# A change to a kernel

A Trainium2 kernel in Tile. Each change is traced through the code before it is run; then its result is given, and at the end why.

## The inputs

From the reference program:

~~~python
D_MODEL = 2048
BATCH = 1
SEQ = 256
DEPTH = 1
HEAD_DIM = 128
ROPE_THETA = 10000.0
Q_BLOCK = 128
NEG_INF = -1e30
FOX_HEADS = 6
NSA_HEADS = 4
CMP_LEN = 32
CMP_STRIDE = 16
CMP_HIDDEN = 256
SLC_LEN = 64
SLC_TOPN = 16
WIN = 512
SLC_FORCE = 1e4
DSA_HEADS = 6
DSA_KV_RANK = 256
IDX_HEADS = 16
IDX_DIM = 64
IDX_TOPK_MAX = 256
D_FF = ((8 * D_MODEL + 3 * 256 - 1) // (3 * 256)) * 256
PLE_DIM = 256
ALPHA = (2 * DEPTH) ** 0.25
BETA = (8 * DEPTH) ** -0.25
IN_COLS = sum(w for _, w in SPLITS)
kernel_name = 'hybrid_fox_nsa_dsa_deepnorm'
_drawn_inputs = setup_inputs
def setup_inputs(seed: int = 0) -> dict:
    key = jax.random.key(seed)
    ks = jax.random.split(key, 24)
    L, D = DEPTH, D_MODEL
    cw = CMP_LEN * HEAD_DIM
    def nrm(k, shape, s):
        return jax.random.normal(k, shape, jnp.float32) * s
    return {
        'x': nrm(ks[0], (BATCH, SEQ, D), 1.0),
        'p': nrm(ks[1], (DEPTH, BATCH, SEQ, PLE_DIM), 1.0),
        'w_in': nrm(ks[2], (L, D, IN_COLS), D ** -0.5),
        'fox_f_bias': 3.0 + nrm(ks[3], (L, FOX_HEADS), 0.5),
        'nsa_pe_k': nrm(ks[4], (L, CMP_LEN, HEAD_DIM), 0.1),
        'nsa_pe_v': nrm(ks[5], (L, CMP_LEN, HEAD_DIM), 0.1),
        'nsa_cmp_k1': nrm(ks[6], (L, cw, CMP_HIDDEN), cw ** -0.5),
        'nsa_cmp_k2': nrm(ks[7], (L, CMP_HIDDEN, HEAD_DIM), CMP_HIDDEN ** -0.5),
        'nsa_cmp_v1': nrm(ks[8], (L, cw, CMP_HIDDEN), cw ** -0.5),
        'nsa_cmp_v2': nrm(ks[9], (L, CMP_HIDDEN, HEAD_DIM), CMP_HIDDEN ** -0.5),
        'dsa_kv_norm': 1.0 + nrm(ks[10], (L, DSA_KV_RANK), 0.02),
        'dsa_kv_up': nrm(ks[11], (L, DSA_KV_RANK, 2 * HEAD_DIM), DSA_KV_RANK ** -0.5),
        'w_br_fox': nrm(ks[12], (L, FOX_HEADS * HEAD_DIM, D), (FOX_HEADS * HEAD_DIM) ** -0.5),
        'w_br_nsa': nrm(ks[13], (L, NSA_HEADS * HEAD_DIM, D), (NSA_HEADS * HEAD_DIM) ** -0.5),
        'w_br_dsa': nrm(ks[14], (L, DSA_HEADS * HEAD_DIM, D), (DSA_HEADS * HEAD_DIM) ** -0.5),
        'w_out': nrm(ks[15], (L, D, D), BETA * D ** -0.5),
        'ln1_g': 1.0 + nrm(ks[16], (L, D), 0.02),
        'ln1_b': nrm(ks[17], (L, D), 0.02),
        'w_ffn_in': nrm(ks[18], (L, D, 2 * D_FF), BETA * D ** -0.5),
        'w_ffn_out': nrm(ks[19], (L, D_FF, D), BETA * D_FF ** -0.5),
        'ln2_g': 1.0 + nrm(ks[20], (L, D), 0.02),
        'ln2_b': nrm(ks[21], (L, D), 0.02),
        'w_ple_in': nrm(ks[22], (L, PLE_DIM, D), BETA * PLE_DIM ** -0.5),
        'w_ple_gate': nrm(ks[23], (L, D, D), D ** -0.5),
    }
def setup_inputs(seed=0):
    import zlib
    import numpy as np
    out = dict(_drawn_inputs(seed))
    spreads = {}
    factors = {'nsa_pe_k': 8.0,
     'nsa_pe_v': 7.818,
     'nsa_cmp_k1': 3.347,
     'nsa_cmp_k2': 3.238,
     'dsa_kv_norm': 8.0,
     'ln1_g': 8.341,
     'ln1_b': 8.123,
     'ln2_g': 8.657,
     'ln2_b': 8.327,
     'fox_f_bias': 3.867}
    for name, (base, spread) in spreads.items():
        noise = np.random.default_rng([zlib.crc32(name.encode()), seed]).standard_normal(out[name].shape)
        drawn = base * np.exp(spread * noise) if base else spread * noise
        out[name] = jnp.asarray(drawn.astype(out[name].dtype))
    for name, factor in factors.items():
        out[name] = (out[name] * factor).astype(out[name].dtype)
    return out
~~~

## The kernel

This version passes the check below. Parts that the changes do not touch are left out, as marked.

~~~python
import math
from contextlib import ExitStack, nullcontext
import numpy as np
import concourse.bass as bass
import concourse.tile as tile
from concourse import mybir
from concourse._compat import with_exitstack
F32 = mybir.dt.float32
F32R = mybir.dt.float32r
AF = mybir.ActivationFunctionType
ALU = mybir.AluOpType
P = 128
S = 256
DM = 2048
KT = DM // P
DFF = 5632
HD = 128
SCALE = HD ** -0.5
ALPHA = 2.0 ** 0.25
NEG = -1e30
BIG = 3e38
WIDTH, TICKS, YS, YC = 3, 3, 2, 3
LONG1, LONG2, LONG3 = 8, 4, 5
WARM = 9
BEFORE = 4
SEVEN_GATES = (1, 2, 4, 5, 6)
SEVEN, SEVEN_MORE, SEVEN_MIX, SEVEN_OUT = (2, 4, 6), (2, 4, 5, 6), (2, 4, 6), (2, 4, 7, 9, 12, 14, 16)
STAY, AHEAD = 2, 1
NCMP = 15
PSUM = bass.MemoryType.PSUM
_W = [
# ... lines 32 to 41 left out
def _cols(name, a=0, b=None):
    o, w = _OFF[name]
    return (o + a, o + (w if b is None else b))
CHUNKS = {
    "c1": [_cols("dsa_ckv"), _cols("nsa_kc"), _cols("idx_k"), _cols("idx_w"), _cols("fox_f"), _cols("nsa_g")],
# ... lines 47 to 55 left out
CONST = {}
def _const_array():
    parts, at = [], 0
    def add(name, a):
        nonlocal at
        full = np.zeros((P, a.shape[1]), np.float32)
        full[: a.shape[0]] = a
        CONST[name] = (at, a.shape[1])
        at += a.shape[1]
        parts.append(full)
    i = np.arange(P)
    causal = np.where(i[None, :] <= i[:, None], 0.0, NEG).astype(np.float32)
    def tables(dim):
        inv = np.float32(1.0) / (np.float32(10000.0) ** (np.arange(0, dim, 2, dtype=np.float32) / np.float32(dim)))
        ang = np.arange(S, dtype=np.float32)[:, None] * inv[None, :].astype(np.float32)
        return np.cos(ang).astype(np.float32), np.sin(ang).astype(np.float32)
# ... lines 72 to 79 left out
    for h in range(2):
        add(f"cos{h}", np.concatenate([c[h * P:(h + 1) * P]] * 2, 1))
        add(f"sin{h}", s[h * P:(h + 1) * P])
    CONST["second"] = (0, at)
    add("mask", np.concatenate([causal, np.zeros((P, P), np.float32), causal], 1))
    ends = np.arange(NCMP) * 16 + 31
# ... lines 86 to 94 left out
_CONSTS = _const_array()
@with_exitstack
def build(ctx: ExitStack, tc: tile.TileContext, A: dict):
    nc = tc.nc
    PE, DVE, ACT, POOL = nc.tensor, nc.vector, nc.scalar, nc.gpsimd
    keep = ctx.enter_context(tc.tile_pool(name="keep", bufs=1))
    wp = ctx.enter_context(tc.tile_pool(name="wp", bufs=4))
    k4 = ctx.enter_context(tc.tile_pool(name="k4", bufs=16))
    gp = ctx.enter_context(tc.tile_pool(name="gp", bufs=3))
    acc = ctx.enter_context(tc.tile_pool(name="acc", bufs=4, space=PSUM))
    scp = ctx.enter_context(tc.tile_pool(name="scp", bufs=4, space=PSUM))
    ident = keep.tile([P, P], F32, name="ident")
    def acc_tile():
        return acc.tile([P, 512], F32, name="acc")
    def sc_tile():
        return scp.tile([P, 512], F32, name="sc")
    split_last, loaded = [], [None, None]
    def halves(src, hi, lo):
        split_last[:] = [ACT.activation(hi, src, AF.Copy).ins, DVE.tensor_sub(lo, src, hi.bitcast(F32)).ins]
    def weight_group(src, nk, w, pool=None):
        raw = wp.tile([P, 1024], F32, name="raw", bufs=3)
        if pool is None:
            hi = wp.tile([P, 1024], F32R, name="whi")
            lo = wp.tile([P, 1024], F32R, name="wlo")
        elif callable(pool):
            hi, lo = pool()
        else:
            hi, lo = (pool.tile([P, 1024], F32R, name=f"w{x}4", tag="k4") for x in "hl")
        n = nk * w
        loaded[1] = nc.sync.dma_start(raw[:, :n].rearrange("p (k w) -> p k w", k=nk), src).ins
        halves(raw[:, :n], hi[:, :n], lo[:, :n])
        v = lambda t: t[:, :n].rearrange("p (k w) -> p k w", k=nk)
        return v(hi), v(lo)
    side, now, newest = [], [0], [None]
    def add(gen, *after):
        task = {"gen": gen, "after": after, "done": False, "at": 0}
        side.append(task)
        return task
    def tick():
        now[0] += 1
        active = [t for t in side if all(u["done"] for u in t["after"])][:WIDTH]
        for t in [t for t in active if t["at"] <= now[0]][:TICKS]:
            try:
                t["at"] = now[0] + (next(t["gen"]) or 1)
            except StopIteration:
                t["done"] = True
                side.remove(t)
    def on_the_side(gen):
        add(gen)["at"] = now[0] + next(gen)
    first = [None, 0]
    def behind():
        first[1] -= 1
        return tc.issue_after(first[0]) if first[0] is not None and first[1] < 0 else nullcontext()
    def gemm(src, X, kt, w, sizes=(), spare=(), between=None, parts=1, rider=None, bank=None):
        ps = [(bank or acc_tile)() for _ in range(1 + parts)]
        cols = [[(ps[0][:, :w], slice(0, w))], []]
        for i in range(parts):
            cols[1].append((ps[1 + i][:, :w // parts], slice(i * w // parts, (i + 1) * w // parts)))
        nk = 1
        while nk * 2 * w <= 1024 and nk < 8:
            nk *= 2
        rest, at = list(sizes), 0
        while at < kt:
            W = []
            sizes = rest.pop(0) if rest else [nk]
            many = len(sizes) > 4
            for g, n in enumerate(sizes):
                n = min(n, kt - at)
                pool = spare[g] if many and g < len(spare) else None
# ... lines 164 to 185 left out
    class Forms:
        def __init__(self, pool, other):
            self.t, self.later, self.pool, self.other = {}, {}, pool, other
        def put(self, p, X, pool=None, tag="k4"):
            t = (pool or self.pool).tile([P, 2, 4, P], F32R, name="xf", tag=tag)
            self.t[p] = t
            k = 2 * p % 4
            h, l = (t[:, k:k + 2, :].bitcast(F32) for t in X.t[p // 2])
            s = self.other.tile([P, 8, P], F32, name="xs", tag="k4")
            if p // 2 in X.raw:
                raw = X.raw[p // 2][:, k:k + 2, :]
            else:
                raw = s[:, 4:8, :].rearrange("p (k h) t -> p k (h t)", k=2)
                DVE.tensor_add(raw, h, l)
            a = [[raw[:, k, h * P:(h + 1) * P] for k in range(2)] for h in range(2)]
            DVE.tensor_add(s[:, 0, :], a[1][0], a[1][1])
            DVE.tensor_sub(s[:, 1, :], s[:, 0, :], a[0][0])
            DVE.tensor_sub(s[:, 2, :], a[1][0], a[0][0])
            DVE.tensor_sub(s[:, 3, :], a[0][1], s[:, 1, :])
            halves(s[:, 0:4, :], t[:, 0], t[:, 1])
        def __call__(self, p, j):
            return self.t[p][:, 0, j, :], self.t[p][:, 1, j, :]
    def pair_gemm(a, b, X, F, seven, kt, pool, banks, mid=None, out=None, slots=None, defer=False, long=0, spare=(),
                  between=None, riders={}, ahead=None, behind_=None, loads_behind=None):
        own, other = banks
        c = [[own() for _ in range(2)] for _ in range(2)]
        m = {}
        hs = [slice(0, P), slice(P, S)]
        np_, last = kt // 2, max(seven)
        def product(o, x, w, first=False, stop=False):
            (xh, xl), (h, l) = x, w
            PE.matmul(o, xh, h, start=first, stop=False)
            PE.matmul(o, xl, h, start=False, stop=False)
            PE.matmul(o, xh, l, start=False, stop=stop)
        def split(src, name, pool):
            n = src.shape[1]
            hi, lo = (pool.tile([P, 2, 512], F32R, name=f"w{name}{x}", tag="k4" if pool is slots else f"w{name}{x}")
                      for x in ("hi", "lo"))
            halves(src, hi[:, :n, :], lo[:, :n, :])
            return [(hi[:, i, :], lo[:, i, :]) for i in range(n)]
        def leave():
            t = [(out[j] if out else g_tile)() for j in range(2)]
            e = [[t[j][:, h, :] for j in range(2)] for h in range(2)]
            ACT.copy(e[0][0], m[1])
            DVE.tensor_add(e[0][1], e[0][0], m[6])
            DVE.tensor_add(e[1][0], e[0][1], m[7])
            DVE.tensor_add(e[1][1], e[1][0], m[5])
            DVE.tensor_add(e[0][1], e[0][1], m[5])
            return [[(mid or (lambda h, j, o: o))(h, j, e[h][j]) for j in range(2)] for h in range(2)]
        def load(p):
            if p == 0 and ahead:
                ra = rb = raw = None
            elif slots:
                rb, ra = (slots.tile([P, 2, 512], F32, name=f"raw{x}", tag="k4") for x in "ba")
                raw = None
            else:
                raw = pool.tile([P, 4, 512], F32, name="raw8", bufs=3)
                rb, ra = raw[:, 0:2, :], raw[:, 2:4, :]
            if rb is not None:
                with tc.issue_after(loads_behind) if loads_behind is not None else nullcontext():
                    nc.sync.dma_start(rb, b[:, 2 * p:2 * p + 2, :])
                    loaded[0] = nc.sync.dma_start(ra, a[:, 2 * p:2 * p + 2, :]).ins
            x = [[tuple(t[:, hs[h]] for t in X(2 * p + k)) for k in range(2)] for h in range(2)]
            for q in F.later.pop(p, [p + 1] if p + 1 in seven and p + 1 not in F.t else []):
                F.put(q, X)
            return ra, rb, raw, x
        def plain(p, h, x, w):
            for j in range(2):
                for k in range(2):
                    product(c[h][j], x[h][k], w[j][k], p == 0 and k == 0, p == np_ - 1 and k == 1)
        def finals(halves_=(0, 1)):
            for h in halves_:
                for j in range(2):
                    DVE.tensor_add(e[h][j], e[h][j], c[h][j])
            return e
        for p in range(np_ - long):
            ra, rb, raw, x = load(p)
            if p not in seven:
                w = ahead if p == 0 and ahead else [split(ra, "", wp), split(rb, "", wp)]
                if p == last + 1:
                    with tc.issue_after(split_last[0]), tc.issue_after(split_last[1]):
                        e = leave()
                newest[0] = w[1][1][1]
                for h in range(2):
                    plain(p, h, x, w)
                if p in riders:
                    riders[p]()
                tick()
                continue
            with tc.issue_after(behind_) if behind_ is not None and not m else nullcontext():
                t = [wp.tile([P, 1024], F32, name="raw", bufs=3).rearrange("p (k w) -> p k w", k=2) for _ in range(2)]
                if slots:
                    DVE.tensor_sub(t[0][:, 0, :], rb[:, 0, :], rb[:, 1, :])
                    DVE.tensor_sub(t[0][:, 1, :], rb[:, 0, :], ra[:, 0, :])
                else:
                    DVE.tensor_tensor(t[0], raw[:, 0:1, :].broadcast_to([P, 2, 512]), raw[:, 1:3, :], op=ALU.subtract)
                DVE.tensor_sub(t[1][:, 0, :], rb[:, 1, :], t[0][:, 1, :])
                DVE.tensor_sub(t[1][:, 1, :], ra[:, 1, :], t[1][:, 0, :])
                b11, b21 = split(ra, "", wp)
                b22, = split(rb[:, 1:2, :], "", wp)
                t3, t1 = split(t[0], "t", slots or pool)
                t2, t4 = split(t[1], "t", slots or pool)
            first, stop = not m, p == last
            for n in (1, 5, 6, 7):
                if first:
                    m[n] = other()
            product(m[1], x[0][0], b11, first, stop)
            product(c[0][0], x[0][1], b21)
            product(c[0][1], F(p, 3), b22)
            product(m[7], F(p, 2), t3, first, stop)
            product(m[5], F(p, 0), t1, first, stop)
            product(m[6], F(p, 1), t2, first, stop)
            product(c[1][0], x[1][1], t4)
            tick()
        if long:
            W = []
            for i, p in enumerate(range(np_ - long, np_)):
                ra, rb, _, x = load(p)
                name, q = spare[i - 2] if i >= 2 else ("", wp)
                W.append((p, x, [split(ra, name, q), split(rb, name, q)]))
            for h in range(2):
                for p, x, w in W:
# ... lines 308 to 310 left out
                if h == 0:
                    between()
            return e
        return finals if defer else finals()
    class Halves:
        raw = {}
        def __init__(self, *pools):
            self.t = []
            for pool in pools:
                self.add(pool)
        def add(self, pool):
            self.t.append(tuple(pool.tile([P, 4, S], F32R, name=f"k4{x}", tag="k4") for x in "hl"))
        def __call__(self, k):
            h, l = self.t[k // 4]
            return h[:, k % 4, :], l[:, k % 4, :]
        def put(self, k, n, half, src, hi_from=None):
            h, l = self.t[k // 4]
            c = slice(half * P, (half + 1) * P)
            halves(src, h[:, k % 4:k % 4 + n, c], l[:, k % 4:k % 4 + n, c])
    def to_dmajor(X, k0, src, half, raw=None, bank=None):
        tp = (bank or sc_tile)()
        for i in range(4):
            PE.transpose(tp[:, i * P:(i + 1) * P], src[:, i * P:(i + 1) * P], ident)
        tp = tp.rearrange("p (n t) -> p n t", n=4)
        if X is not None:
            X.put(k0, 4, half, tp)
        if raw is not None:
            raw(half, k0, tp)
    def g_tile():
        return gp.tile([P, 2, 512], F32, name="g", tag="g")
    def gates(n):
        G = {}
        for b, name in enumerate(("fox", "nsa")):
            ps = gemm(A["gate"][b * 4 + n], X, KT, 512)
            G[name] = g_tile()
            for h in range(2):
                ACT.activation(G[name][:, h, :], ps[h], AF.Sigmoid)
        return G
    with ExitStack() as at:
        ka = at.enter_context(tc.tile_pool(name="ka", bufs=7))
        cp = at.enter_context(tc.tile_pool(name="cp", bufs=1))
        tm = at.enter_context(tc.tile_pool(name="tm", bufs=2))
        sm = at.enter_context(tc.tile_pool(name="sm", bufs=4))
        ones = cp.tile([P, P], F32, name="ones")
        DVE.memset(ones, 1.0)
        pw = sc_tile()
        for _ in range(WARM):
            PE.matmul(pw[:, :P], ones, ones, start=True, stop=True)
        X = Halves(*[k4] * 4)
        x_at = [0]
        def load_x(k):
            while x_at[0] <= k:
                k0 = x_at[0]
                n = 1 if k0 < 2 else 2
                raw = tm.tile([P, 2, S], F32, name="ra", bufs=4)
                nc.sync.dma_start(raw[:, :n], A["xT"][:, k0:k0 + n, :])
                h, l = X.t[k0 // 4]
                b = slice(k0 % 4, k0 % 4 + n)
                halves(raw[:, :n], h[:, b, :], l[:, b, :])
                x_at[0] = k0 + n
        def X_first(k):
            load_x(k)
            return X(k)
        cst = cp.tile([P, _CONSTS.shape[1]], F32, name="cst")
        C = {n: cst[:, a:a + w] for n, (a, w) in CONST.items()}
        gkv = cp.tile([P, 256], F32, name="gkv")
        fbias = cp.tile([P, 6], F32, name="fbias")
        peT = cp.tile([P, 2, 32], F32, name="peT")
        kvup = cp.tile([P, 2, 256], F32, name="kvup")
        cmp2 = cp.tile([P, 2, 2, P], F32, name="cmp2")
        half_c = cp.tile([P, 2], F32, name="half_c")
        n1, n2 = CONST["first"][1], CONST["second"][1]
        def load(tile, src, part=None):
            t = tile if part is None else tile[:, part]
            corner = t
            while len(corner.shape) > 2:
                corner = corner[:, 0]
            POOL.tensor_copy(corner[:1, :1], newest[0].bitcast(F32)[:1, :1])
            nc.sync.dma_start(t, src if part is None else src[:, part])
        def load_first():
            load(cst, A["consts"], slice(0, n1))
            load(gkv, A["dsa_kv_norm"].partition_broadcast(P))
            load(fbias, A["fox_f_bias"].partition_broadcast(P))
            DVE.tensor_copy(ident, C["ident"])
            POOL.memset(half_c, -0.5)
        def load_rest():
            load(kvup, A["kvup"])
            yield
            load(cst, A["consts"], slice(n1, n2))
            yield 3
            load(cst, A["consts"], slice(n2, cst.shape[1]))
            yield 3
            load(peT, A["peT"])
            load(cmp2, A["cmp2"])
        def bc_heads(t, nh):
            return t.unsqueeze(1).broadcast_to([t.shape[0], nh, t.shape[1]])
        def rope(src, nh, d, cos, sin, out):
            n = src.shape[0]
            h = d // 2
            tb = tm.tile([P, 512], F32, name="rb", bufs=1)
            s3 = src.rearrange("p (n d) -> p n d", n=nh)
            o3 = out.rearrange("p (n d) -> p n d", n=nh)
            b3 = tb[:n, :nh * d].rearrange("p (n d) -> p n d", n=nh)
            DVE.tensor_tensor(o3, s3, bc_heads(cos, nh), op=ALU.mult)
            DVE.tensor_tensor(b3[:, :, :h], s3[:, :, h:], bc_heads(sin, nh), op=ALU.mult)
            DVE.tensor_tensor(b3[:, :, h:], s3[:, :, :h], bc_heads(sin, nh), op=ALU.mult)
            DVE.tensor_sub(o3[:, :, :h], o3[:, :, :h], b3[:, :, :h])
            DVE.tensor_add(o3[:, :, h:], o3[:, :, h:], b3[:, :, h:])
        def transposed(src, dst, copy=None):
            n = src.shape[1] // P
            tp = sc_tile()
            for i in range(n):
                PE.transpose(tp[:, i * P:(i + 1) * P], src[:, i * P:(i + 1) * P], ident)
            (copy or ACT.copy)(dst, tp[:, :n * P].rearrange("p (n t) -> p n t", n=n))
        def softmax(qT, kT, mask, gate, out):
# ... lines 426 to 428 left out
            p = tm.tile([P, 384], F32, name="p", bufs=3)
            nm = sm.tile([P, 2], F32, name="nm")
            rs = sm.tile([P, 2], F32, name="rs")
# ... lines 432 to 436 left out
            rr = sm.tile([P, 2], F32, name="rr")
# ... lines 438 to 447 left out
        def probs():
            return tm.tile([P, 384], F32, name="pT", bufs=4)
        def values(po, v, pT, start, stop):
            PE.matmul(po[:, 0:S], v(0), pT[:, 0:S], start=start, stop=False)
            PE.matmul(po[:, P:S], v(1), pT[:, S:384], start=False, stop=stop)
        def put_o(hl, po):
            halves(po[:, :S], *hl)
        def chunk(name, **kw):
            w = sum(b - a for a, b in CHUNKS[name])
            return gemm(A["att_" + name], kw.pop("x", X), KT, w, **kw)
        hs = [slice(0, P), slice(P, S)]
        nsT = ka.tile([P, 4, S], F32, name="nsT", tag="ka")
        dkT = ka.tile([P, 4, S], F32, name="dkT", tag="ka")
        vt = ka.tile([P, 2, 512], F32, name="vt", tag="ka")
        ssq = cp.tile([P, 2], F32, name="ssq")
        rms = cp.tile([P, 2], F32, name="rms")
        zs = cp.tile([P, 2, 98], F32, name="zs")
        g_nsa = cp.tile([P, 12, 2], F32, name="g_nsa")
        cum = cp.tile([P, 2, 6], F32, name="cum")
        lf = cp.tile([P, 4, 2, 6], F32, name="lf")
        sel = cp.tile([P, 384], F32, name="sel")
        work = cp.tile([P, 384], F32, name="work")
        cmpv = cp.tile([NCMP, P], F32, name="cmpv")
        cmpk = cp.tile([P, NCMP], F32, name="cmpk")
        pc8 = cp.tile([P, 8, NCMP], F32, name="pc8")
        mx = cp.tile([P, 3, 8], F32, name="mx")
        O = Halves(*[k4] * 4)
        blk = [None, None]
        R = {}
        def ra():
            return tm.tile([P, 512], F32, name="ra", bufs=4)
        def rc():
            return tm.tile([P, P], F32, name="rc")
        def after_c1(ps):
# ... lines 482 to 498 left out
            nT = ka.tile([P, 4, S], F32, name="nT", tag="ka")
# ... lines 500 to 534 left out
        def values_c(ps):
            t = ra()
            for h in range(2):
                ACT.copy(t[:, hs[h]], ps[h][:, 384:512])
            yield
            tp = sc_tile()
            for h in range(2):
                PE.transpose(tp[:, hs[h]], t[:, hs[h]], ident)
            ACT.copy(nsT[:, 3, :], tp[:, :S])
        def blocks(j):
            raw = nsT[:, 2 + j, :]
            win = bass.AP(tensor=raw.tensor, offset=raw.offset, ap=[list(raw.ap[0]), [1, 32], [16, NCMP]])
            b = ka.tile([P, 32, 32], F32, name=f"blk{j}", tag="ka")
            POOL.memset(b[:, :, NCMP:], 0.0)
            DVE.tensor_tensor(b[:, :, :NCMP], win, peT[:, j, :].unsqueeze(2).broadcast_to([P, 32, NCMP]), op=ALU.add)
            blk[j] = b
        def queries(ps, nh, d, dst):
            w = nh * d
            pre = "i" if d == 64 else ""
            ts = []
            for h in range(2):
                t = ra()
                rope(ps[h][:, :w], nh, d, C[f"{pre}cos{h}"], C[f"{pre}sin{h}"], t[:, :w])
                ts.append(t)
            yield
            for h in range(2):
                transposed(ts[h][:, :w], dst(h))
                yield
        def key_queries(ps):
            ts = []
            for h in range(2):
                t = ra()
                rope(ps[h], 4, P, C[f"cos{h}"], C[f"sin{h}"], t)
                ts.append(t)
            yield
            for h in range(2):
                tp = sc_tile()
                for i in range(4):
                    PE.transpose(tp[:, i * P:(i + 1) * P], ts[h][:, i * P:(i + 1) * P], ident)
                tv = tp.rearrange("p (n t) -> p n t", n=4)
                ACT.copy(dkT[:, 0:2, hs[h]], tv[:, 0:2, :])
                DVE.tensor_copy(nsT[:, 0:2, hs[h]], tv[:, 2:4, :])
                yield
        def index_scores(i, q):
            if i == 0:
                POOL.tensor_copy(work, C["mask"])
            for j in range(4):
                ts = []
                for e in range(2):
# ... lines 584 to 587 left out
                    t = tm.tile([P, 384], F32, name="ri")
# ... lines 589 to 594 left out
        def choose():
            m8 = sm.tile([P, 8], F32, name="m8")
            for c in (slice(0, P), slice(P, 384)):
                for r in range(8):
                    DVE.max(m8, work[:, c])
                    DVE.match_replace(out=work[:, c], in_to_replace=m8, in_values=work[:, c], imm_value=-BIG)
                    if r % 4 == 3:
                        yield
            DVE.tensor_scalar(sel, work, -2e38, NEG, op0=ALU.is_gt, op1=ALU.mult)
            DVE.tensor_tensor(sel, sel, C["mask"], op=ALU.min)
        def dsa_head(n, qT):
            pT = probs()
            yield from softmax(qT, dkT[:, 2, :], sel, None, pT)
            yield
            po = sc_tile()
            values(po, lambda b: vt[:, b, 256:384], pT, True, True)
            put_o(O(10 + n), po)
        def compress(j):
            blocks(j)
            yield
            ph = sc_tile()
            for g in range(0, 8, 2):
                ws = []
                for i in range(2):
                    w = g_tile().rearrange("p a (b n) -> p (a b) n", n=256)
                    nc.sync.dma_start(w, A["cmp1"][j, :, (g + i) * 4:(g + i + 1) * 4, :])
                    ws.append(w)
                yield
                for i in range(2):
                    for l in range(4):
                        PE.matmul(ph[32 * l:32 * (l + 1), :256], blk[j][:, (g + i) * 4 + l, :], ws[i][:, l, :],
                                  start=(g + i == 0), stop=(g + i == 7), tile_position=(0, 32 * l))
                yield
            hid = tm.tile([P, 256], F32, name="hid", bufs=1)
            ACT.copy(hid, ph[:, :256])
            yield
            pg = sc_tile()
            for n in range(2):
                PE.matmul(pg[:, n * 16:n * 16 + NCMP], hid[:, n * P:(n + 1) * P], C["four"],
                          start=True, stop=True)
            x = sm.tile([P, 2, NCMP], F32, name="gx")
            u = sm.tile([P, 2, NCMP], F32, name="gu")
            DVE.tensor_copy(x, pg[:, :32].rearrange("p (n c) -> p n c", n=2)[:, :, :NCMP])
            DVE.tensor_mul(u, x, x)
            DVE.tensor_mul(u, u, x)
            DVE.scalar_tensor_tensor(u, u, 0.044715, x, op0=ALU.mult, op1=ALU.add)
            ACT.activation(u, u, AF.Tanh, scale=math.sqrt(2.0 / math.pi))
            DVE.tensor_scalar(u, u, 1.0, 0.5, op0=ALU.add, op1=ALU.mult)
            DVE.tensor_mul(u, u, x)
            yield 2
            pv = sc_tile()
            for n in range(2):
                PE.matmul(pv[:NCMP, :P], u[:, n, :], cmp2[:, j, n, :], start=(n == 0), stop=(n == 1))
            if j == 1:
                DVE.tensor_copy(cmpv, pv[:NCMP, :P])
                return
            t = rc()
            rope(pv[:NCMP, :P], 1, P, C["cosc"][:NCMP, :], C["sinc"][:NCMP, :], t[:NCMP, :P])
            yield
            tp = sc_tile()
            PE.transpose(tp[:, :NCMP], t[:NCMP, :P], ident[:NCMP, :NCMP])
            DVE.tensor_copy(cmpk, tp[:, :NCMP])
# ... lines 657 to 674 left out
        def nsa_head(n, nq):
# ... lines 676 to 682 left out
            pcT = tm.tile([NCMP, S], F32, name="pcT")
# ... lines 684 to 690 left out
        def fox_head(n, ps):
            t = tm.tile([P, 2, 256], F32, name="rf")
            fq = ka.tile([P, 3, S], F32, name="fq", bufs=2)
            fv = fq[:, 2, :].rearrange("p (h d) -> p h d", h=2)
            for h in range(2):
                ACT.copy(t[:, h, :], ps[h][:, :256])
                ACT.copy(fv[:, h, :], ps[h][:, 256:384])
            yield
            for h in range(2):
                transposed(t[:, h, :], fq[:, 0:2, hs[h]])
            tp = sc_tile()
            for h in range(2):
                PE.transpose(tp[:, hs[h]], cum[:, h, n:n + 1].to_broadcast([P, P]), ident)
            bias = tm.tile([P, 384], F32, name="fb")
            DVE.scalar_tensor_tensor(bias[:, :P], tp[:, :P], cum[:, 0, n:n + 1], C["mask"][:, :P],
                                     op0=ALU.subtract, op1=ALU.add, reverse0=True)
            DVE.scalar_tensor_tensor(bias[:, P:], tp[:, :S], cum[:, 1, n:n + 1], C["mask"][:, P:],
                                     op0=ALU.subtract, op1=ALU.add, reverse0=True)
            yield
            pT = probs()
            yield from softmax(fq[:, 0, :], fq[:, 1, :], bias, None, pT)
            yield
            po = sc_tile()
            values(po, lambda b: fv[:, b, :], pT, True, True)
            put_o(O(4 + n), po)
        def run(gen, *after):
            n = next(gen) or 1
            t = add(gen, *after)
            t["at"] = now[0] + n
            return t
        def later_load():
            yield 7
            load_first()
        T = {}
        lf_task = add(later_load())
        ps = chunk("c1", x=X_first, sizes=[[1], [1]])
        assert lf_task["done"]
        T["c1"] = run(after_c1(ps))
        lc = add(load_rest())
        iq = []
        for i in range(2):
            ps = chunk(f"c{2 + i}")
            q = ka.tile([P, 4, S], F32, name="iq", tag="ka")
# ... lines 734 to 738 left out
        dq = ka.tile([P, 4, S], F32, name="dq", tag="ka")
# ... lines 740 to 744 left out
        nq = ka.tile([P, 4, S], F32, name="nq", tag="ka")
        T["nq"] = run(queries(ps, 3, P, lambda h: nq[:, 0:3, hs[h]]))
        T["v"] = add(compress(1), T["k"], T["vc"])
        ps = chunk("c5")
        T["kq"] = run(key_queries(ps))
        for n in range(2):
            add(dsa_head(4 + n, dkT[:, n, :]), T["kq"], T["choose"])
# ... lines 752 to 760 left out
            run(fox_head(n, ps))
        G0 = gates(0)
        first[0] = None
        while side:
            tick()
    part = ctx.enter_context(ExitStack())
    mp = part.enter_context(tc.tile_pool(name="mp", bufs=5, side="right", reuse_waits="tile"))
    gw = ExitStack()
    gq = gw.enter_context(tc.tile_pool(name="gq", bufs=3, reuse_waits="tile"))
    gf = gw.enter_context(tc.tile_pool(name="gf", bufs=4, reuse_waits="tile"))
    F = Forms(gf, mp)
    def two_gates(a, b, *banks, out=None, ahead=None, seven=SEVEN_GATES):
        e = pair_gemm(A["gate"][a], A["gate"][b], X, F, seven, KT, gq, banks, out=out, ahead=ahead)
        for t in e:
            for o in t:
                ACT.activation(o, o, AF.Sigmoid)
        return [[t[j] for t in e] for j in range(2)]
    def held():
        return mp.tile([P, 2, 512], F32, name="held", tag="k4")
    dsa = {}
    first_weights = []
    def split_first(a, b, pool):
        if pool is k4:
            raw = [pool.tile([P, 2, 512], F32, name="wr4", tag="k4") for _ in range(2)]
        else:
            t = pool.tile([P, 4, 512], F32, name="raw8", bufs=3)
            raw = [t[:, 2:4, :], t[:, 0:2, :]]
        for r, src in ((raw[1], b), (raw[0], a)):
            nc.sync.dma_start(r, src[:, 0:2, :])
        first_weights.clear()
        for r in raw:
            hi, lo = (wp.tile([P, 2, 512], F32R, name=f"w{x}", tag=f"w{x}") for x in ("hi", "lo"))
            halves(r, hi, lo)
            first_weights.append([(hi[:, k, :], lo[:, k, :]) for k in range(2)])
    def gates_of(n):
        if n:
            fox, nsa = two_gates(n, 4 + n, acc_tile, sc_tile, ahead=first_weights, seven=SEVEN_GATES if n < 3 else SEVEN_MORE)
        else:
            fox, nsa = ([G0[name][:, h, :] for h in range(2)] for name in ("fox", "nsa"))
        if n % 2 == 0:
            dsa[n], dsa[n + 1] = two_gates(8 + n, 9 + n, sc_tile, acc_tile, out=(held, g_tile if n else held),
                                              seven=SEVEN_MORE if n else SEVEN_GATES)
        return {"fox": fox, "nsa": nsa, "dsa": dsa[n]}
# ... lines 804 to 806 left out
    def keep_mix(n, mix):
        put, done = None, lambda h, k0, tp: ACT.copy(mixes[n][:, :, h * P:(h + 1) * P], tp)
        if n in (1, 2):
            mixes[n] = mp.tile([P, 4, S], F32, name="mix", tag="k4")
        else:
            mixT.add(k4b if n else mp)
            put, done = mixT, None
        yield 1 if n < 3 else 2
        for h in range(2):
            to_dmajor(put, 4 * n, mix[h], h, done, acc_tile if n == 3 else sc_tile)
# ... lines 817 to 819 left out
    for n in range(4):
        G = gates_of(n)
        if n == 3:
            gw.close()
            yp = ctx.enter_context(tc.tile_pool(name="yp", bufs=8, reuse_waits="tile"))
            st = ctx.enter_context(tc.tile_pool(name="st", bufs=2, reuse_waits="tile"))
            ep = ctx.enter_context(tc.tile_pool(name="ep", bufs=2, reuse_waits="tile"))
            k4b = part.enter_context(tc.tile_pool(name="k4b", bufs=10, reuse_waits="tile"))
            late = Halves(k4b)
            halves(mixes[2], *late.t[0])
            late.t.insert(0, Halves(mp).t[0])
            halves(mixes[1], *late.t[0])
            mixT.t += late.t
            F = Forms(k4, k4)
# ... lines 834 to 836 left out
        split_next = [lambda n=n: split_first(A["gate"][n], A["gate"][4 + n], gq) for n in (1, 2, 3)]
        split_next.append(lambda: split_first(A["w_out"][0], A["w_out"][1], k4))
        for name, kt, k0 in (("dsa", 6, 10), ("nsa", 4, 0), ("fox", 6, 4)):
            ps = gemm(A["br_" + name][n], lambda k: O(k0 + k), kt, 512, bank=branch_banks[n][name],
                      rider=split_next[n] if name == "fox" else None)
            g = G[name]
            for h in range(2):
                DVE.tensor_mul(g[h], g[h], ps[h])
                if mix is not None:
                    last_mix = DVE.tensor_add(g[h], g[h], mix[h]).ins
            mix = g
        on_the_side(keep_mix(n, mix))
    dram = ctx.enter_context(tc.tile_pool(name="dram", bufs=9, space=bass.MemoryType.DRAM))
    Y = [[yp.tile([P, 512], F32, name="y") for _ in range(4)] for _ in range(2)]
    mhalf = keep.tile([P, 1], F32, name="mhalf")
    POOL.memset(mhalf, -0.5)
    def residual(n, h, ps, old, stats):
        DVE.scalar_tensor_tensor(Y[h][n], old, ALPHA, ps[h], op0=ALU.mult, op1=ALU.add)
        DVE.bn_stats(stats[h][:, n, :], Y[h][n])
    def new_stats():
        return [st.tile([P, 4, 6], F32, name=f"stats{h}") for h in range(2)]
    def params(g, b, pool, after=None):
        out = []
        for n in range(4):
            t = pool.tile([P, 2, 512], F32, name="gb", tag="k4")
            if after is not None:
                POOL.tensor_copy(t[:1, :, :1], after.bitcast(F32)[:1, :2].unsqueeze(2))
            for i, a in enumerate((g, b)):
                nc.gpsimd.dma_start(t[:, i, :], A[a][n * 512:(n + 1) * 512].partition_broadcast(P))
            out.append(t)
        return out
    def gated_input(pool, at, ep):
        pT = tuple(pool.tile([P, 2, S], F32R, name=f"pT{x}", tag="k4") for x in "hl")
        pr = g_tile()
        nc.sync.dma_start(pr[:, 0, :], A["pT"].rearrange("p k t -> p (k t)"))
        halves(pr[:, 0, :], pT[0].rearrange("p k t -> p (k t)"), pT[1].rearrange("p k t -> p (k t)"))
        for n in range(at, at + 2):
            ps = gemm(A["ple_in"][n], lambda k: (pT[0][:, k, :], pT[1][:, k, :]), 2, 512)
            e = ep.tile([P, 2, 512], F32, name="ple", tag="k4")
            for h in range(2):
                ACT.copy(e[:, h, :], ps[h])
            E.append(e)
    def layer_norm(h, stats, gb, T):
        mv = st.tile([P, 2], F32, name="mv")
        rstd = st.tile([P, 1], F32, name="rstd")
        DVE.bn_aggr(mv, stats[h])
        DVE.tensor_scalar(rstd, mv[:, 1:2], 1e-5, None, op0=ALU.add)
        POOL.tensor_tensor(rstd, rstd, mhalf, op=ALU.pow)
        for n in range(4):
            y = Y[h][n]
            DVE.scalar_tensor_tensor(y, y, mv[:, 0:1], gb[n][:, 0, :], op0=ALU.subtract, op1=ALU.mult)
            DVE.scalar_tensor_tensor(y, y, rstd, gb[n][:, 1, :], op0=ALU.mult, op1=ALU.add)
            to_dmajor(T, 4 * n, y, h)
    def add_and_norm(src, X, kt, old, params_of, extra, T, long, spare, first=None, pair=None, extra_at=None):
# ... lines 891 to 894 left out
            def load_old():
                with tc.issue_after(loaded[0]):
                    o.extend(old(j) for j in range(2))
            def mid(h, j, e):
                DVE.scalar_tensor_tensor(Y[h][j], o[j][h], ALPHA, e, op0=ALU.mult, op1=ALU.add)
                return Y[h][j]
            finals = pair(mid, {SEVEN_MIX[0] + 1: load_old})
            def rider():
                if extra_at:
                    finals()
                for h in range(2):
                    for j in range(2):
                        DVE.bn_stats(stats[h][:, j, :], Y[h][j])
# ... lines 908 to 924 left out
            def first_half(ps):
                residual(n, 0, ps, o[0], stats)
                T()
                layer_norm(0, stats, gb, T.x)
# ... lines 929 to 932 left out
        def __init__(self, pool):
            self.x, self.pool = Halves(), pool
        def __call__(self):
            for _ in range(4):
                self.x.add(self.pool)
    def x_tile(n):
        t = k4b.tile([P, 2, 512], F32, name="xt", tag="k4")
        nc.sync.dma_start(t, A["x"][:, :, n * 512:(n + 1) * 512].rearrange("h p c -> p h c"))
        return t[:, 0, :], t[:, 1, :]
    E = []
    later = Later(k4)
    add_and_norm(A["w_out"], mixT, KT, x_tile, lambda: params("ln1_g", "ln1_b", k4b, newest[0]),
                 lambda: gated_input(k4, 0, ep), later, LONG1, lambda: [k4] * (LONG1 - 4),
                 pair=lambda mid, riders: pair_gemm(A["w_out"][0], A["w_out"][1], mixT, F, SEVEN_MIX, KT, None, (sc_tile, acc_tile), mid, riders=riders, slots=k4, defer=True, ahead=first_weights,
                                               behind_=last_mix, loads_behind=loaded[1]),
                 extra_at=2)
    hT = later.x
    actT = Halves()
    def first_chunk():
        g = g_tile()
        ps = gemm(A["ffn_in"][0], hT, KT, 512, sizes=[[2] * LONG3], spare=[k4b] * (LONG3 - 4))
        for h in range(2):
            ACT.activation(g[:, h, :], ps[h], AF.Silu)
        ps = gemm(A["ffn_in"][11], hT, KT, 512)
        for h in range(2):
            DVE.tensor_mul(g[:, h, :], g[:, h, :], ps[h])
        return [g[:, h, :] for h in range(2)]
    def next_chunk(c, pool, banks):
        e = pair_gemm(A["ffn_in"][c], A["ffn_in"][11 + c], hT, F, SEVEN if c == 1 else SEVEN_MORE, KT, pool, banks)
        for g, u in e:
            ACT.activation(g, g, AF.Silu)
            DVE.tensor_mul(g, g, u)
        return [g for g, _ in e]
    spilled = {}
    def keep_act(c, g, bank):
        if c < STAY:
            actT.add(k4)
            put, done = actT, None
        else:
            t = fa.tile([P, 4, S], F32, name="act")
            put, done = None, lambda h, k0, tp: ACT.copy(t[:, :, h * P:(h + 1) * P], tp)
        for h in range(2):
            yield 1
            to_dmajor(put, 4 * c, g[h], h, done, bank)
        if c >= STAY:
            spilled[c] = dram.tile([P, 4, S], F32, name="actd")
            nc.sync.dma_start(spilled[c], t)
    g = first_chunk()
    part.close()
    fw = ctx.enter_context(tc.tile_pool(name="fw", bufs=4))
    fa = ctx.enter_context(tc.tile_pool(name="fa", bufs=1))
    F = Forms(k4, k4)
    on_the_side(keep_act(0, g, acc_tile))
    for p in SEVEN:
        F.put(p, hT)
    F.later[4] = [p for p in SEVEN_MORE if p not in SEVEN]
    for c in range(1, 11):
        banks = (sc_tile, acc_tile) if c % 2 else (acc_tile, sc_tile)
        on_the_side(keep_act(c, next_chunk(c, fw, banks), banks[0]))
    class Acts:
        def __init__(self):
            self.t, self.raw = list(actT.t), {}
        def __call__(self, k):
            for c in range(len(self.t), min(k // 4 + AHEAD + 1, 11)):
                raw = self.raw[c] = g_tile().rearrange("p h (k t) -> p (h k) t", t=S)
                nc.sync.dma_start(raw, spilled[c])
                self.t.append(Halves(k4).t[0])
                halves(raw, *self.t[c])
            return Halves.__call__(self, k)
    stats = new_stats()
    F = Forms(k4, k4)
    later, gb = Later(k4), []
    def out_pair(n, banks, **kw):
        def mid(h, j, e):
            DVE.scalar_tensor_tensor(Y[h][n + j], Y[h][n + j], ALPHA, e, op0=ALU.mult, op1=ALU.add)
            return Y[h][n + j]
        pair_gemm(A["ffn_out"][n], A["ffn_out"][n + 1], Acts(), F, SEVEN_OUT, 44, fw, banks, mid, **kw)
    def add_stats(h, n):
        for j in range(2):
            DVE.bn_stats(stats[h][:, n + j, :], Y[h][n + j])
    def first_half():
        add_stats(0, 2)
        later()
        layer_norm(0, stats, gb, later.x)
# ... lines 1017 to 1025 left out
    def gated(n, h, c, o, s):
        ACT.activation(s, o, AF.Sigmoid)
        gated_sum(n, h, c, s)
    def gated_sum(n, h, c, s):
        DVE.tensor_mul(s, s, E[n][:, h, c])
        DVE.tensor_add(s, s, Y[h][n][:, c])
        nc.sync.dma_start(A["out"][h, :, n * 512 + c.start:n * 512 + c.stop], s)
    def group_tiles():
        t = fw.tile([P, 4, 512], F32R, name="raw8", bufs=3)
        return [t[:, i:i + 2, :].rearrange("p k w -> p (k w)") for i in (0, 2)]
# ... lines 1036 to 1041 left out
    def first_sum():
        with tc.issue_after(split_last[1]):
            for h in range(2):
                gated_sum(0, h, all_, s0[:, h, :])
    F = Forms(k4, k4)
# ... lines 1047 to 1051 left out
    def rider():
        for h, e in enumerate(finals()):
            for j in range(2):
                gated(1 + j, h, all_, e[j], e[j])
# ... lines 1056 to 1060 left out
def _tiles(w, width):
    k, n = w.shape
    return np.ascontiguousarray(w.reshape(k // P, P, n // width, width).transpose(2, 1, 0, 3))
# ... lines 1064 to 1088 left out
def kernel(**inputs):
    import concourse.bacc as bacc
    from concourse.bass_utils import run_bass_kernel_spmd
    nc = bacc.Bacc("TRN2", target_bir_lowering=False, num_devices=1)
    arrays = _pack(inputs)
    A = {n: nc.dram_tensor(n, a.shape, mybir.dt.from_np(a.dtype), kind="ExternalInput").ap() for n, a in arrays.items()}
    A["out"] = nc.dram_tensor("out", (2, P, DM), F32, kind="ExternalOutput").ap()
    with tile.TileContext(nc) as tc:
        build(tc, A)
    r = run_bass_kernel_spmd(nc, [arrays], core_ids=[0])
    return r.results[0]["out"].reshape(1, S, DM)
~~~

## The check

Each version is built for the chip and then run in the instruction-level simulator with its race detector on. The run must end, and the outputs must be finite and agree with the reference within bounds. A version can fail by a data race, a semaphore race, a deadlock, NaN or inf, wrong values, a read of memory that it has not written, or a refusal by the build. The simulator fills memory that was never written with NaN and refuses most reads of bytes that still belong to an earlier tile. Tile gives a tile its slot at its first write; tiles of one tag take their slots in the order in which the code first writes them, while other ready work may be reordered; a deadlock over slots is found when the kernel is built.

## Change 1, to the kernel above

~~~diff
--- before.py
+++ after.py
@@ -25,7 +25,9 @@
 BEFORE = 4
 SEVEN_GATES = (1, 2, 4, 5, 6)
 SEVEN, SEVEN_MORE, SEVEN_MIX, SEVEN_OUT = (2, 4, 6), (2, 4, 5, 6), (2, 4, 6), (2, 4, 7, 9, 12, 14, 16)
-STAY, AHEAD = 2, 1
+STAY, AHEAD = 1, 1
+SEVEN_MOST, PREPARED = (2, 3, 4, 5, 6), tuple((c, 2) for c in range(2, 11))
+PREPARE_FROM, SLOW, FAST = 20, (3, 4), (1, 2)
 NCMP = 15
 PSUM = bass.MemoryType.PSUM
 _W = [
@@ -103,6 +105,8 @@
     gp = ctx.enter_context(tc.tile_pool(name="gp", bufs=3))
     acc = ctx.enter_context(tc.tile_pool(name="acc", bufs=4, space=PSUM))
     scp = ctx.enter_context(tc.tile_pool(name="scp", bufs=4, space=PSUM))
+    dram = ctx.enter_context(tc.tile_pool(name="dram", bufs=10, space=bass.MemoryType.DRAM))
+    prepared = {}
     ident = keep.tile([P, P], F32, name="ident")
     def acc_tile():
         return acc.tile([P, 512], F32, name="acc")
@@ -125,13 +129,18 @@
         halves(raw[:, :n], hi[:, :n], lo[:, :n])
         v = lambda t: t[:, :n].rearrange("p (k w) -> p k w", k=nk)
         return v(hi), v(lo)
-    side, now, newest = [], [0], [None]
+    side, beside, now, newest = [], [], [0], [None]
     def add(gen, *after):
         task = {"gen": gen, "after": after, "done": False, "at": 0}
         side.append(task)
         return task
     def tick():
         now[0] += 1
+        for t in [t for t in beside if t["at"] <= now[0]]:
+            try:
+                t["at"] = now[0] + (next(t["gen"]) or 1)
+            except StopIteration:
+                beside.remove(t)
         active = [t for t in side if all(u["done"] for u in t["after"])][:WIDTH]
         for t in [t for t in active if t["at"] <= now[0]][:TICKS]:
             try:
@@ -206,7 +215,7 @@
         def __call__(self, p, j):
             return self.t[p][:, 0, j, :], self.t[p][:, 1, j, :]
     def pair_gemm(a, b, X, F, seven, kt, pool, banks, mid=None, out=None, slots=None, defer=False, long=0, spare=(),
-                  between=None, riders={}, ahead=None, behind_=None, loads_behind=None):
+                  between=None, riders={}, ahead=None, behind_=None, loads_behind=None, prepared={}):
         own, other = banks
         c = [[own() for _ in range(2)] for _ in range(2)]
         m = {}
@@ -241,7 +250,10 @@
             else:
                 raw = pool.tile([P, 4, 512], F32, name="raw8", bufs=3)
                 rb, ra = raw[:, 0:2, :], raw[:, 2:4, :]
-            if rb is not None:
+            if p in prepared:
+                nc.sync.dma_start(raw[:, 1:2, :], b[:, 2 * p + 1:2 * p + 2, :])
+                loaded[0] = nc.sync.dma_start(ra, a[:, 2 * p:2 * p + 2, :]).ins
+            elif rb is not None:
                 with tc.issue_after(loads_behind) if loads_behind is not None else nullcontext():
                     nc.sync.dma_start(rb, b[:, 2 * p:2 * p + 2, :])
                     loaded[0] = nc.sync.dma_start(ra, a[:, 2 * p:2 * p + 2, :]).ins
@@ -272,19 +284,27 @@
                     riders[p]()
                 tick()
                 continue
-            with tc.issue_after(behind_) if behind_ is not None and not m else nullcontext():
-                t = [wp.tile([P, 1024], F32, name="raw", bufs=3).rearrange("p (k w) -> p k w", k=2) for _ in range(2)]
-                if slots:
-                    DVE.tensor_sub(t[0][:, 0, :], rb[:, 0, :], rb[:, 1, :])
-                    DVE.tensor_sub(t[0][:, 1, :], rb[:, 0, :], ra[:, 0, :])
-                else:
-                    DVE.tensor_tensor(t[0], raw[:, 0:1, :].broadcast_to([P, 2, 512]), raw[:, 1:3, :], op=ALU.subtract)
-                DVE.tensor_sub(t[1][:, 0, :], rb[:, 1, :], t[0][:, 1, :])
-                DVE.tensor_sub(t[1][:, 1, :], ra[:, 1, :], t[1][:, 0, :])
+            if p in prepared:
+                t = [pool.tile([P, 2, 512], F32R, name=f"wt{x}") for x in ("hi", "lo", "hi", "lo")]
+                for i in range(4):
+                    nc.sync.dma_start(t[i].bitcast(F32), prepared[p][:, 2 * i:2 * i + 2, :])
+                (t3, t1), (t2, t4) = [(t[0][:, i, :], t[1][:, i, :]) for i in range(2)], [(t[i][:, 0, :], t[i][:, 1, :]) for i in (2, 3)]
                 b11, b21 = split(ra, "", wp)
                 b22, = split(rb[:, 1:2, :], "", wp)
-                t3, t1 = split(t[0], "t", slots or pool)
-                t2, t4 = split(t[1], "t", slots or pool)
+            else:
+                with tc.issue_after(behind_) if behind_ is not None and not m else nullcontext():
+                    t = [wp.tile([P, 1024], F32, name="raw", bufs=3).rearrange("p (k w) -> p k w", k=2) for _ in range(2)]
+                    if slots:
+                        DVE.tensor_sub(t[0][:, 0, :], rb[:, 0, :], rb[:, 1, :])
+                        DVE.tensor_sub(t[0][:, 1, :], rb[:, 0, :], ra[:, 0, :])
+                    else:
+                        DVE.tensor_tensor(t[0], raw[:, 0:1, :].broadcast_to([P, 2, 512]), raw[:, 1:3, :], op=ALU.subtract)
+                    DVE.tensor_sub(t[1][:, 0, :], rb[:, 1, :], t[0][:, 1, :])
+                    DVE.tensor_sub(t[1][:, 1, :], ra[:, 1, :], t[1][:, 0, :])
+                    b11, b21 = split(ra, "", wp)
+                    b22, = split(rb[:, 1:2, :], "", wp)
+                    t3, t1 = split(t[0], "t", slots or pool)
+                    t2, t4 = split(t[1], "t", slots or pool)
             first, stop = not m, p == last
             for n in (1, 5, 6, 7):
                 if first:
@@ -721,7 +741,29 @@
         def later_load():
             yield 7
             load_first()
+        def prepare():
+            for i, (c, p) in enumerate(PREPARED):
+                slow, fast = SLOW if i < 3 else FAST
+                rb, ra, t, h = (k4.tile([P, 2, 512], F32, name=f"pre{x}", tag="k4") for x in "bath")
+                for r, n in ((rb, 11 + c), (ra, c)):
+                    nc.sync.dma_start(r, A["ffn_in"][n][:, 2 * p:2 * p + 2, :])
+                yield fast + 2
+                DVE.tensor_sub(t[:, 0, :], rb[:, 0, :], rb[:, 1, :])
+                DVE.tensor_sub(t[:, 1, :], rb[:, 0, :], ra[:, 0, :])
+                yield 1
+                DVE.tensor_sub(rb[:, 1, :], rb[:, 1, :], t[:, 1, :])
+                DVE.tensor_sub(ra[:, 1, :], ra[:, 1, :], rb[:, 1, :])
+                halves(t, h.bitcast(F32R), t.bitcast(F32R))
+                yield 1
+                for r in (rb, ra):
+                    halves(r[:, 1, :], r[:, 0, :].bitcast(F32R), r[:, 1, :].bitcast(F32R))
+                yield fast
+                d = prepared.setdefault(c, {})[p] = dram.tile([P, 8, 512], F32, name="pre")
+                for j, r in enumerate((h, t, rb, ra)):
+                    nc.sync.dma_start(d[:, 2 * j:2 * j + 2, :], r)
+                yield slow
         T = {}
+        beside.append({"gen": prepare(), "at": PREPARE_FROM})
         lf_task = add(later_load())
         ps = chunk("c1", x=X_first, sizes=[[1], [1]])
         assert lf_task["done"]
@@ -761,7 +803,7 @@
             run(fox_head(n, ps))
         G0 = gates(0)
         first[0] = None
-        while side:
+        while side or beside:
             tick()
     part = ctx.enter_context(ExitStack())
     mp = part.enter_context(tc.tile_pool(name="mp", bufs=5, side="right", reuse_waits="tile"))
@@ -846,7 +888,6 @@
                     last_mix = DVE.tensor_add(g[h], g[h], mix[h]).ins
             mix = g
         on_the_side(keep_mix(n, mix))
-    dram = ctx.enter_context(tc.tile_pool(name="dram", bufs=9, space=bass.MemoryType.DRAM))
     Y = [[yp.tile([P, 512], F32, name="y") for _ in range(4)] for _ in range(2)]
     mhalf = keep.tile([P, 1], F32, name="mhalf")
     POOL.memset(mhalf, -0.5)
@@ -958,7 +999,8 @@
             DVE.tensor_mul(g[:, h, :], g[:, h, :], ps[h])
         return [g[:, h, :] for h in range(2)]
     def next_chunk(c, pool, banks):
-        e = pair_gemm(A["ffn_in"][c], A["ffn_in"][11 + c], hT, F, SEVEN if c == 1 else SEVEN_MORE, KT, pool, banks)
+        e = pair_gemm(A["ffn_in"][c], A["ffn_in"][11 + c], hT, F, SEVEN if c == 1 else SEVEN_MOST, KT, pool, banks,
+                      prepared=prepared.get(c, {}))
         for g, u in e:
             ACT.activation(g, g, AF.Silu)
             DVE.tensor_mul(g, g, u)
@@ -985,7 +1027,7 @@
     on_the_side(keep_act(0, g, acc_tile))
     for p in SEVEN:
         F.put(p, hT)
-    F.later[4] = [p for p in SEVEN_MORE if p not in SEVEN]
+    F.later[4] = [p for p in SEVEN_MOST if p not in SEVEN]
     for c in range(1, 11):
         banks = (sc_tile, acc_tile) if c % 2 else (acc_tile, sc_tile)
         on_the_side(keep_act(c, next_chunk(c, fw, banks), banks[0]))
~~~

### Trace

1. The hunks in order.
 - Constants: `STAY` goes 2 to 1. `SEVEN_MOST` adds p=3 to the Strassen-like set. `PREPARED` is (c, 2) for c=2..10. Pace constants are added.
 - Pool `dram` moves to the top with bufs 9 to 10, and the dict `prepared` is added.
 - `tick` gains a list `beside`, outside `WIDTH`.
 - `pair_gemm` and its `load` take `prepared`: partial loads into `raw8`, and four tiles `wthi`, `wtlo`, `wthi`, `wtlo` filled by DMA from DRAM.
 - `prepare()` uses four `k4` tiles per trip and one DRAM tile `pre`.
 - The drain loop becomes `while side or beside`.
 - `next_chunk` and `F.later[4]` use `SEVEN_MOST`.

2. DRAM slots. `keep_act` spills when `c >= STAY`, now c=1..10, which is ten `actd` tiles against bufs=10. `prepare` makes nine `pre` tiles, c=2..10, also against 10. No slot is reused in either tag, and every reader names the tile that was written. Tile tracks the DRAM write before each read, so the store and reload are ordered by its semaphore.

3. Does `STAY = 1` break `Acts`? `self.t` starts with length 1.
 - At p=0, k=0, the range is `range(1, min(0+2, 11))`, so c=1 is loaded from `spilled[1]` into a g tile, split into `k4`, and kept in `raw[1]`.
 - The first `F.put` in `SEVEN_OUT` is for p=2, called in `load(1)`. It reads `X.t[1]` and, where it is present, `X.raw[1]`; both exist.
 - At k=43 the bound is min(12, 11)=11, so c=10 is the last.
 - The new raw view [P,4,256] gives `raw[:, k:k+2, :]` the same shape the old chunks 2 to 10 had.
 The path covers chunk 1.

4. F forms. For c=1 the set is `SEVEN` = (2, 4, 6), all put beforehand. `load(4)` pops [3, 5] and puts both. At `load(2)`, p+1=3 is not in `SEVEN`, so no double put occurs. From c=2 on, 2, 3, 4, 5, 6 are all in `F.t`. `last` = 6, and p=7 is plain, so `leave()` runs at p=7. `m` is opened at p=2 with `first` and closed at p=6.

5. `k4` in the FFN phase, of 16 slots: hT 8, actT now 2 (was 4), F 5 (was 4), total 15, plus one `xs` temporary, total 16. Puts of 3 and 5 run one after the other. When `xs` for 5 is wanted, 8+2+5=15 are held, and `xs` for 3 has been released after its `halves`. It fits exactly.

6. Arithmetic of `prepare`. The old path gives t3=rb0-rb1, t1=rb0-ra0, t2=rb1-t1, t4=ra1-t2. The new one gives t[:,0]=t3, t[:,1]=t1, rb[:,1]=t2, ra[:,1]=ra1-t2=t4. `halves(t, h, t)` copies the high part to h, then writes t-h over t at the same addresses, which is elementwise in place. `halves(r[:, 1, :], r[:, 0, :], r[:, 1, :])` puts high in row 0, low in row 1; row 0 was last needed by t. The store order h, t, rb, ra matches the reload: (t3,t1) from t[0], t[1] and t2, t4 from t[2], t[3]. Operand `a` is `ffn_in[c]` and `b` is `ffn_in[11+c]` in both places. Values agree.

7. Is unwritten SBUF read in the prepared branch? `load` writes raw[:,1:2] (rb row 1) and raw[:,2:4] (ra). The branch reads `split(ra)` and `rb[:, 1:2, :]`. Row 0 of raw is never read. `p in prepared` holds only at p=2, and `slots` is None there, so `raw` is a tile.

8. Space and legality. `wthi` and `wtlo` are the tags `split` already uses in `fw`, with equal shape; a trip takes two of each against bufs 4. The DMA destination is `t[i].bitcast(F32)` from an F32 DRAM tile, so no cast is asked of the sync queue; the Trainium skill ties casts to the software path. The bytes were rounded to F32R by the earlier ACT and DVE writes, so the low and high parts stay valid. Whether the builder traces rounding through a DMA is not printed.

9. `k4` in the first phase is the tight place. X holds 8 slots until the last gates; O claims 2 per group at its first write, 8 in all. `prepare` needs 4 at a time. Can it meet full slots? Trip starts are 20, 35, 50, 65, 74, 83, 92, 101, 110; each slow trip is 6+1+1+4+3=15 and each fast trip 4+1+1+2+1=9, ending at 119. A 512-wide gemm has eight groups of two k tiles; if `gemm` ticks once per group (that line is left out), fifteen or so gemms give about 120 ticks, so the last trip falls near the end of the gates.

10. By then heads have probably written O. With two O groups written 4 slots are free and a trip fits; with three only 2 are free, and a later trip must wait for X or O. Is that a cycle? X is last read by `two_gates(3, 7, ...)`, whose weights come from `wp` and `gq`. No `k4` tile between `prepare` and that read is required: `split_first(..., k4)` comes only after the last gates. Nothing in that chain reads `prepared`, and its first reader is chunk c=2 of the FFN. So waiting trips would be freed by X through work that does not depend on them, provided Tile lets that ready work pass. The slot order itself gives no closed cycle. The exact tick of each O write rests on left-out lines of `gemm`, `softmax` and `nsa_head`.

11. Neighbours. `prepare` changes `split_last` and `loaded` only as other `halves` calls do: it updates `split_last` but issues its own DMAs without touching `loaded`. In `leave()`, `split_last` was just set by the plain split at p=7. The drain loop terminates, because `prepare` is finite. All nine `prepared` entries exist in Python before `next_chunk(2, ...)` is traced. PSUM is untouched by `prepare`.

12. Weighing: values, shapes, DRAM slots and FFN slots close. The riskiest new access is the `k4` allocation in `prepare` against X and O. The line that leaves an exit is the last X read in `two_gates`, which needs no later `k4` tile. A slot deadlock is the main remaining risk, with a builder refusal of DMA-filled F32R operands behind it. The forecast is a pass, with moderate confidence.

Verdict before the run: it passes the check (chance of passing: 62 in 100).

### Result

The version deadlocked.

~~~text
DeadlockException: Deadlock detected!
Tile k4h_132 (needed by I-2590, InstActivation from kernel.py::117) is waiting for a slot of tag 'k4' of pool 'k4' (bufs=16); all of that tag's slots are held by k4h_100, k4h_102, k4h_104, k4h_106, k4h_130, k4h_134, k4h_136, k4l_101, k4l_103, k4l_105, k4l_107, k4l_131, k4l_135, k4l_137, prea_2582, preb_2581.
Tile sc_3235 (needed by I-3236, InstMatmult from kernel.py::443) is waiting for a slot of tag 'sc' (without tag= or offset=, a tile's tag is its name) of pool 'scp' (bufs=4); all of that tag's slots are held by sc_2587, sc_2718, sc_2928, sc_3140.
If the tiles on a line above must be live at the same time, raise bufs= for their tag or give some of them another tag.
  line 1138, in kernel: with tile.TileContext(nc) as tc:
~~~

## Trying a fix

All 16 `k4` slots are taken: X by k4h_100 to k4l_107 (8), three O groups by k4h_130, 134, 136 and their `l` tiles (6), and preb_2581, prea_2582 (2). k4h_132 is O's group 1, first written by a fox head. `prepare` claims `rb` and `ra`, yields, and only then writes `t` and `h`. The fox write falls in that gap, so it waits for the pair, the pair waits for `t` behind it, and X and O are read later. Thus `sc` tiles, likely fox results, fill scp too. X and O alone need 8 + 8, so no trip fits after the third group. The `beside` pacing set this off. A repair must place every trip's claims before group 3 or 1; doing so at those writes depends on no tick count and keeps all nine trips.

~~~diff
--- before.py
+++ after.py
@@ -149,4 +149,8 @@
                 t["done"] = True
                 side.remove(t)
+    def finish_beside():
+        while beside:
+            for _ in beside.pop()["gen"]:
+                pass
     def on_the_side(gen):
         add(gen)["at"] = now[0] + next(gen)
@@ -629,4 +633,6 @@
             po = sc_tile()
             values(po, lambda b: vt[:, b, 256:384], pT, True, True)
+            if n > 1:
+                finish_beside()
             put_o(O(10 + n), po)
         def compress(j):
@@ -733,4 +739,5 @@
             po = sc_tile()
             values(po, lambda b: fv[:, b, :], pT, True, True)
+            finish_beside()
             put_o(O(4 + n), po)
         def run(gen, *after):
~~~

Before the drain only O groups 0 and 2 can be claimed, so X 8, O 4 and one trip 4 make exactly 16. Trips read inputs alone, so each ends and frees its slots, and the remaining O groups follow in code order. Nothing new is allocated. The drain gathers several trips at one place. A left-out write to O in `nsa_head` likely touches group 0 only. The tight FFN count of 16 and the DMA-filled F32R tiles stay untested; a pass is more likely than not. Chance of passing: 72 in 100.

The patched version passed the check.

The run confirms that the slot cycle is gone with all nine trips kept; the patched version was not run on a chip. The patch cures the fault and gives up the pacing of whatever trips remain at the drain. That `nsa_head` writes group 0 alone was a guess at left-out lines, though `("nsa", 4, 0)` agrees with it. Neither call of `finish_beside` was tested alone. The try said that a repair must place every trip's claims before group 3 or 1. That is too wide: while the trips keep sharing the 16 slots with X and O, it is enough that every trip's claims come before the third O group is claimed. The message itself names two other ways, more `bufs=` or another tag; more `bufs=` was not tried, nor was draining in `put_o`.

## Why change 1 failed

The rule comes from the statement of the check: Tile gives a slot at the first write, and a cycle over slots is found when the kernel is built. Before the change, X and O were likely the only users of `k4` in this phase, and together they fill it exactly. That fit left no room for a third user once O was mostly written, and none was there.

On a chip. The build stops while the instructions are being ordered, so no program exists and nothing reaches a chip.

The trace in hindsight. Step 10 went wrong. It asked the right question and found that three O groups leave two slots, then closed with "No `k4` tile between `prepare` and that read is required". O itself is such a tile. The printed loop runs `gemm(A["br_" + name][n], lambda k: O(k0 + k), kt, 512, ...)` for `n = 0`, with `("fox", 6, 4)` reading O(4) to O(9), before `two_gates` at n = 3 reads X for the last time. As both write PSUM tiles of a shared tag, which take their slots in code order, freeing X rests on the very group that was waiting.

The step also counted a trip as all four tiles or none. The code claims two by `nc.sync.dma_start(r, ...)` and the other two only after `yield fast + 2`, so a trip can hold two slots and starve. The patched version runs every remaining trip to its end in the code before the third group can be written, so no trip is left half claimed there.

Step 12 repeats the false exit. The slot totals of steps 2 and 5 recount correctly, but step 5 has an order wrong: `put` writes `xs` before `xf`, so 8+2+4=14 slots are held when `xs` for 5 is wanted, and the peak is still 16. The two risks named beside the deadlock, the full FFN slots and the F32R tiles filled by DMA, did not show in the run of the patched version.

To carry over. When a change adds temporaries to a tag whose slots are already promised to long-lived tiles, add the full demand, including tiles claimed part-way through a trip. Before counting on a holder to be freed, check whether its last reader comes after a reader of the tile that is waiting and depends on it, by data or by the slot order of a tag.
